# A change to a kernel

A Trainium2 kernel in Tile. Each change is traced through the code before it is run; then its result is given, and at the end why.

## The inputs

From the reference program:

~~~python
D_MODEL = 1024
BATCH = 1
SEQ = 512
DEPTH = 1
CTX_LEN = 256
GRID_W = 64
CHUNK = 128
ROWS_PER_CHUNK = CHUNK // GRID_W
EPS = 1e-6
SSD_HEAD_DIM = 64
SSD_HEADS = D_MODEL // SSD_HEAD_DIM
SSD_WIDTH = SSD_HEADS * SSD_HEAD_DIM
SSD_GROUPS = 4
SSD_STATE = 128
SSD_CONV = 3
DT_MIN = 0.001
DT_MAX = 0.1
GN = SSD_GROUPS * SSD_STATE
N_XBC = SSD_WIDTH + 2 * GN
N_SCAN = N_XBC + 2 * SSD_HEADS
MLP_WIDTH = D_MODEL
MLP_GROUP_DIM = 128
MLP_GROUPS = MLP_WIDTH // MLP_GROUP_DIM
N_IN = N_SCAN + SSD_WIDTH + 2 * MLP_WIDTH + 2 * D_MODEL
N_EXPERTS = 16
EXPERT_FF = D_MODEL
CAPACITY_FACTOR = 2
kernel_name = 'hybrid_ssd_gmlp_ecmoe_dit_prefix'
_first_inputs = setup_inputs
_narrow_inputs = setup_inputs
~~~

The reference program's inputs, by name, type and shape:

~~~text
x: float32 [1, 512, 1024]
c: float32 [1, 1024]
ctx: float32 [1, 256, 1024]
c_ctx: float32 [1024]
ada_w: float32 [1, 1024, 6144]
ada_b: float32 [1, 6144]
norm1_w: float32 [1, 1024]
norm2_w: float32 [1, 1024]
w_in: float32 [1, 1024, 7200]
conv_w: float32 [1, 3, 2048]
conv_b: float32 [1, 2048]
dt_bias: float32 [1, 2, 16]
a_log: float32 [1, 2, 16]
d_skip: float32 [1, 16]
ssd_norm_w: float32 [1, 1024]
sgu_ln_w: float32 [1, 1024]
sgu_ln_b: float32 [1, 1024]
w_s: float32 [1, 8, 128, 128]
b_s: float32 [1, 8, 128]
w_pa: float32 [1, 1024, 1024]
w_pb: float32 [1, 1024, 1024]
w_o: float32 [1, 1024, 1024]
router_w: float32 [1, 1024, 16]
w_gate: float32 [1, 16, 1024, 1024]
w_up: float32 [1, 16, 1024, 1024]
w_down: float32 [1, 16, 1024, 1024]
final_norm_w: float32 [1024]
~~~

## The kernel

This version passes the check below. Parts that the changes do not touch are left out, as marked.

~~~python
from contextlib import ExitStack, nullcontext
import concourse.bass as bass
import concourse.tile as tile
from concourse import mybir
from concourse._compat import with_exitstack
F32 = mybir.dt.float32
F32R = mybir.dt.float32r
BF = mybir.dt.bfloat16
I32 = mybir.dt.int32
I16 = mybir.dt.int16
AF = mybir.ActivationFunctionType
OP = mybir.AluOpType
PSUM = bass.MemoryType.PSUM
DRAM = bass.MemoryType.DRAM
EPS = 1e-6
GELU_C = 0.7978845608028654
GELU_K = 0.044715
NT = 4
NK = 8
NG = 4
NE = 16
NF = 6
NW = 6
AHEAD = 3
SEGB, RBB, EB, GQB = 2, 2, 2, 1
LAST = ((0, 512), (512, 768), (768, 1024))
ONACT = (1, 3)
@with_exitstack
def tile_backbone(
    ctx: ExitStack,
    tc: tile.TileContext,
    x, c, ctx_tok, c_ctx, ada_w, ada_b, norm1_w, norm2_w, w_in, conv_w, conv_b, dt_bias, a_log,
    d_skip, ssd_norm_w, sgu_ln_w, sgu_ln_b, w_s, b_s, w_pa, w_pb, w_o, router_w,
    w_gate, w_up, w_down, final_norm_w, out,
):
    nc = tc.nc
    V, S, G, T = nc.vector, nc.scalar, nc.gpsimd, nc.tensor
    load = nc.sync.dma_start
    def dram(t, off, ap):
        return bass.AP(tensor=t.tensor, offset=t.offset + off, ap=ap)
    def row_bc(t, off=0, n=1024):
        return dram(t, off, [[0, 128], [1, n]])
    xr, outr = x.rearrange("b s d -> (b s) d"), out.rearrange("b s d -> (b s) d")
    cr = ctx_tok.rearrange("b s d -> (b s) d")
    W = w_in.rearrange("l k n -> (l k) n")
    ADA = ada_w.rearrange("l k n -> (l k) n")
    con = ctx.enter_context(tc.tile_pool(name="con", bufs=1))
    wp = ctx.enter_context(tc.tile_pool(name="wp", bufs=2))
    big = ctx.enter_context(tc.tile_pool(name="big", bufs=2))
    es_s = ExitStack()
    sp = es_s.enter_context(tc.tile_pool(name="sp", bufs=2))
    drp = ctx.enter_context(tc.tile_pool(name="drp", bufs=1, space=DRAM))
    es_mid, es_hl, es_xm, es_xmc = ExitStack(), ExitStack(), ExitStack(), ExitStack()
    mid = es_mid.enter_context(tc.tile_pool(name="mid", bufs=1, side="right"))
    hl = es_hl.enter_context(tc.tile_pool(name="hl", bufs=2, side="right"))
    xmp = es_xm.enter_context(tc.tile_pool(name="xmp", bufs=1, side="right"))
    xcp = es_xmc.enter_context(tc.tile_pool(name="xcp", bufs=1, side="right"))
    def wtile():
        return wp.tile([128, 2048], F32, name="w")
    def split(hi, lo, src, lo_eng=None):
        S.copy(hi, src)
        (lo_eng or V).tensor_sub(lo, src, hi.bitcast(F32))
    def wsplit(hi, lo, src, lo_eng=None):
        with tc.high_priority():
            split(hi, lo, src, lo_eng)
    jp = sp.tile([128, 128], I32, bufs=1)
    G.iota(jp, pattern=[[1, 128]], base=0, channel_multiplier=-1)
    ident = con.tile([128, 128], F32)
    V.tensor_scalar(ident, jp, 0.0, None, op0=OP.is_equal)
    vr = sp.tile([128, 128], F32, bufs=1)
    def rows(r0, t, off, n, way=nc.gpsimd):
        way.dma_start(vr[r0:r0 + n, :], dram(t, off, [[128, n], [1, 128]]))
# ... lines 73 to 76 left out
    xt = big.tile([128, NT, 1024], F32, name="F")
# ... lines 78 to 84 left out
    CW, CB, SNW, LNW, LNB = 40, 88, 104, 112, 120
    le = sp.tile([128, 128], F32, bufs=1)
    ge = sp.tile([128, 128], F32, bufs=1)
    lt = sp.tile([128, 128], F32, bufs=1)
    gt = sp.tile([128, 128], F32, bufs=1)
    ones = mid.tile([128, 128], F32)
    identr = mid.tile([128, 128], F32R)
# ... lines 92 to 97 left out
    jm = sp.tile([128, 32], I32, bufs=1)
    G.iota(jm, pattern=[[1, 32]], base=128, channel_multiplier=-1)
    V.tensor_scalar(jm, jm, 31, None, op0=OP.bitwise_and)
    sel32 = con.tile([128, 32], F32)
    V.tensor_scalar(sel32, jm, 0.0, None, op0=OP.is_equal)
    i16 = con.tile([16, 16], BF)
    V.tensor_scalar(i16, jm[:16, :16], 0.0, None, op0=OP.is_equal)
    alog = sp.tile([128, 32], F32, bufs=1)
    nc.gpsimd.dma_start(alog, row_bc(a_log, 0, 32))
    dtb = sp.tile([128, 1], F32, bufs=1)
    G.memset(dtb, 0.0)
    nc.gpsimd.dma_start(dtb[0:32, :], dram(dt_bias, 0, [[1, 32], [1, 1]]))
    dsk = sp.tile([128, NK], F32, bufs=1)
    dskr = sp.tile([128, 2 * NK], F32, bufs=1)
    nc.gpsimd.dma_start(dskr, row_bc(d_skip, 0, 2 * NK))
    for s in range(2):
        g = slice(64 * s, 64 * s + 64)
        G.tensor_copy(dsk[g, :], dskr[g, :].rearrange("p (k s) -> p s k", s=2)[:, s, :])
    def rsqrt(o, v, scr, n):
        a, y = scr
        V.tensor_scalar(a.bitcast(I32), v.bitcast(I32), 1, None, op0=OP.logical_shift_right)
        V.tensor_scalar(y.bitcast(I32), a.bitcast(I32), -1.0, float(0x5F3759DF), op0=OP.mult, op1=OP.add)
        V.tensor_mul(a, y, y)
        V.tensor_mul(a, a, v)
        V.scalar_tensor_tensor(a, a, -10.0 / 3, a, op0=OP.add, op1=OP.mult)
        V.scalar_tensor_tensor(y, a, 5.0, y, op0=OP.add, op1=OP.mult)
        V.tensor_mul(a, y, y)
        V.scalar_tensor_tensor(a, a, -0.5 * 0.375 ** 3, v, op0=OP.mult, op1=OP.mult)
        V.scalar_tensor_tensor(o, a, 1.5 * 0.375, y, op0=OP.add, op1=OP.mult)
    def conv(pl, pc, m, dl, dc):
        w0, w1, w2 = (hv[:, CW + 16 * k + m:CW + 16 * k + m + 1] for k in range(3))
        b = hv[:, CB + m:CB + m + 1]
        for p, k, d in ((pl, 512, dl), (pc, 256, dc)):
            if p is None:
                continue
            tm = sp.tile([128, 512], F32, name="tm")[:, :k]
            S.activation(tm, p, AF.Identity, bias=b, scale=w1)
            V.scalar_tensor_tensor(tm[:, 1:k], p[:, 0:k - 1], w0, tm[:, 1:k], op0=OP.mult, op1=OP.add)
            V.scalar_tensor_tensor(tm[:, 0:k - 1], p[:, 1:k], w2, tm[:, 0:k - 1], op0=OP.mult, op1=OP.add)
            S.activation(d, tm, AF.Tanh)
            V.scalar_tensor_tensor(d, d, 1.0, tm, op0=OP.add, op1=OP.mult)
    es_p = ExitStack()
    ps = es_p.enter_context(tc.tile_pool(name="ps", bufs=4, space=PSUM))
    def acc():
        return ps.tile([128, 512], F32, name="acc")
    def aux():
        return ps.tile([128, 512], F32, name="aux")
    with tc.tile_pool(name="st", bufs=2) as st:
        vc = mid.tile([128, 128], F32)
        hv = sp.tile([128, 128], F32, bufs=1)
        pv = aux()
        T.transpose(pv[:, :40], vr[:40, :], ident[:40, :40])
        V.tensor_copy(vc[:, :40], pv[:, :40])
        V.tensor_scalar(hv[:, :40], vc[:, :40], 0.5, None, op0=OP.mult)
        adc = sp.tile([128, NK], F32, bufs=1)
        V.tensor_scalar(adc, vc[:, 32:40], 1.0, None, op0=OP.add)
        scp = mid.tile([128, NK, 32], F32)
        V.memset(scp, 0.0)
        th = st.tile([128, 16], F32)
        S.activation(th, hv[:, 0:16], AF.Tanh)
        for s in range(2):
            V.scalar_tensor_tensor(scp[:, :, s], th[:, 8 * s:8 * s + 8], 1.0, hv[:, 8 * s:8 * s + 8],
                                   op0=OP.add, op1=OP.mult)
        aw, wr = {}, {}
        def load_ada(kt):
            aw[kt] = wtile() if kt % 2 else st.tile([128, 2048], F32, name="aw", bufs=1)
            a4 = aw[kt].rearrange("p (k s j) -> p k s j", k=NK, s=2)
            for s in range(2):
                load(a4[:, :, s, :], dram(ADA, s * 1024 + kt * 128, [[6144, 128], [6144 * 128, NK], [1, 128]]))
        def load_g0(kt):
            wr[kt] = st.tile([128, 512], F32, name="w0", bufs=AHEAD)
            r = slice(kt * 128, kt * 128 + 128)
            load(wr[kt][:, 0:256], W[r, 0:256])
            load(wr[kt][:, 256:384], W[r, 1024:1152])
            load(wr[kt][:, 384:512], W[r, 1536:1664])
        ct = st.tile([128, 4096], F32, bufs=1)
# ... lines 174 to 180 left out
        ss = st.tile([128, 6], F32)
        rr = st.tile([128, 6], F32)
        sc1 = st.tile([128, 6], F32)
        sc2 = st.tile([128, 6], F32)
        toks = [xt[:, t, :] for t in range(NT)] + [ct[:, t * 1024:(t + 1) * 1024] for t in range(2)]
        junk = st.tile([128, 1024], BF, bufs=1)
        for grp in ((0, 4), (4, 6)):
# ... lines 188 to 192 left out
            for t in range(*grp):
                if t in ONACT:
                    S.activation(toks[t], toks[t], AF.Copy, scale=rr[:, t:t + 1])
                else:
                    V.tensor_scalar(toks[t], toks[t], rr[:, t:t + 1], None, op0=OP.mult)
        mod = sp.tile([128, NK, 4], F32, bufs=1)
        def gemv(kt):
# ... lines 200 to 204 left out
            ar = st.tile([128, 256], F32, name="ar")
            V.tensor_copy(ar, p[:, :256])
            p = aux()
            for s in range(2):
                T.matmul(p[:, 2 * s:2 * s + 2], ar[:, s * 128:(s + 1) * 128], sel32[:, 0:2], start=True, stop=True)
            V.tensor_scalar(mod[:, kt, 0:2], p[:, 0:2], vc[:, 24 + kt:25 + kt], None, op0=OP.add)
            V.tensor_scalar(mod[:, kt, 2:4], p[:, 2:4], adc[:, kt:kt + 1], vc[:, 16 + kt:17 + kt],
                            op0=OP.add, op1=OP.mult)
            if kt + AHEAD < NK:
                load_ada(kt + AHEAD)
        gemv(0)
        xT = big.tile([128, NK, 512], F32, name="F")
        cT = ct[:, 2048:].rearrange("p (k t) -> p k t", k=NK)
        for kt in range(NK):
            p = aux()
            for t in range(NT):
                T.transpose(p[:, t * 128:(t + 1) * 128], xt[:, t, kt * 128:(kt + 1) * 128], ident)
            S.copy(xT[:, kt, :], p)
        for k2 in range(NK // 2):
            p = aux()
            for j in range(2):
                for t in range(2):
                    T.transpose(p[:, (2 * j + t) * 128:(2 * j + t + 1) * 128],
                                ct[:, t * 1024 + (2 * k2 + j) * 128:t * 1024 + (2 * k2 + j + 1) * 128], ident)
            V.tensor_copy(cT[:, 2 * k2:2 * k2 + 2, :], p)
        xmh = xmp.tile([128, NK, 512], F32R, name="xmh")
        xml = xmp.tile([128, NK, 512], F32R, name="xml")
        xch = xcp.tile([128, NK, 256], F32R)
        xcl = xcp.tile([128, NK, 256], F32R)
        acc0 = [acc() for _ in range(4)]
        accc = [aux() for _ in range(2)]
        cslot = [accc[0][:, 0:256], accc[1][:, 0:256], accc[0][:, 256:512]]
        def modulate(kt):
            if kt + AHEAD < NK:
                load_g0(kt + AHEAD)
            wh = hl.tile([128, 1024], F32R, name="wh")[:, :512]
            wl = hl.tile([128, 1024], F32R, name="wl")[:, :512]
            split(wh, wl, wr[kt])
            V.tensor_scalar(xT[:, kt, :], xT[:, kt, :], mod[:, kt, 2:3], mod[:, kt, 0:1], op0=OP.mult, op1=OP.add)
            split(xmh[:, kt, :], xml[:, kt, :], xT[:, kt, :])
            V.tensor_scalar(cT[:, kt, :], cT[:, kt, :], mod[:, kt, 3:4], mod[:, kt, 1:2], op0=OP.mult, op1=OP.add)
            split(xch[:, kt, :], xcl[:, kt, :], cT[:, kt, :])
            return wh, wl
        def project0(kt, wh, wl):
            st_, sp_ = kt == 0, kt == NK - 1
            for b in range(4):
                bs = slice(b * 128, (b + 1) * 128)
                T.matmul(acc0[b], wh[:, bs], xmh[:, kt, :], start=st_, stop=False)
                T.matmul(acc0[b], wh[:, bs], xml[:, kt, :], start=False, stop=False)
                T.matmul(acc0[b], wl[:, bs], xmh[:, kt, :], start=False, stop=sp_)
            for b in range(3):
                bs = slice(b * 128, (b + 1) * 128)
                first = st_ and b < 2
                T.matmul(cslot[b], wh[:, bs], xch[:, kt, :], start=first, stop=False, skip_group_check=True)
                T.matmul(cslot[b], wh[:, bs], xcl[:, kt, :], start=False, stop=False, skip_group_check=True)
                T.matmul(cslot[b], wl[:, bs], xch[:, kt, :], start=False, stop=sp_, skip_group_check=True)
        pv = aux()
        T.transpose(pv[:, :128], vr, ident)
        V.tensor_copy(vc[:, 40:], pv[:, 40:128])
# ... lines 264 to 273 left out
        y = big.tile([128, NK, 512], F32, name="F")
        grp = {}
        def new_group(g):
            grp[g] = dict(
                BT=sp.tile([128, 512], F32, name="BT"), CT=sp.tile([128, 512], F32, name="CT"),
                xk=sp.tile([128, NT, 256], F32, name="xk"), bk=sp.tile([128, NT, 128], F32, name="bk"),
                xck=sp.tile([128, 2, 256], F32, name="xck"), bck=sp.tile([128, 2, 128], F32, name="bck"))
            return grp[g]
        def to_tokens(src, csrc, dst, cdst):
            p = aux()
            for t in range(NT):
                T.transpose(p[:, t * 128:(t + 1) * 128], src[:, t * 128:(t + 1) * 128], ident)
            S.copy(dst, p.rearrange("p (t n) -> p t n", t=NT))
            p = aux()
            for t in range(2):
                T.transpose(p[:, t * 128:(t + 1) * 128], csrc[:, t * 128:(t + 1) * 128], ident)
            V.tensor_copy(cdst, p[:, :256].rearrange("p (t n) -> p t n", t=2))
        def finish(g, kind, pl, pc):
            d = grp[g]
            m = (2 * g, 2 * g + 1, 8 + g, 12 + g)[kind]
            dl = (y[:, 2 * g, :], y[:, 2 * g + 1, :], d["BT"], d["CT"])[kind]
            cx = sp.tile([128, 256], F32, name="cx") if kind < 3 else None
            conv(pl, pc, m, dl, cx)
            if kind < 2:
                cs = slice(kind * 128, kind * 128 + 128)
                to_tokens(dl, cx, d["xk"][:, :, cs], d["xck"][:, :, cs])
            elif kind == 2:
                to_tokens(dl, cx, d["bk"], d["bck"])
        new_group(0)
        for b in range(4):
            finish(0, b, acc0[b], cslot[b] if b < 3 else None)
    es_d = ExitStack()
    sd = es_d.enter_context(tc.tile_pool(name="sd", bufs=2))
    def hl_tile(a, b):
        return [hl.tile([128, 1024], F32R, name=n)[:, :a * b].rearrange("p (a b) -> p a b", a=a) for n in ("wh", "wl")]
    def block(p, wh, wl, rh, rl):
        for kt in range(NK):
            T.matmul(p, wh[:, kt, :], rh[:, kt, :], start=kt == 0, stop=False)
            T.matmul(p, wh[:, kt, :], rl[:, kt, :], start=False, stop=False)
            T.matmul(p, wl[:, kt, :], rh[:, kt, :], start=False, stop=kt == NK - 1)
    def w_cols(src, c0, n):
        return dram(src, c0, [[src.shape[1], 128], [128 * src.shape[1], NK], [1, n]])
    scr = sd.tile([128, 2, 512], F32, name="seg", bufs=SEGB).rearrange("p a b -> p (a b)")
    dtw = scr[:, :256].rearrange("p (k n) -> p k n", k=NK)
    load(dtw, w_cols(W, 2048, 32))
    scr = sd.tile([128, 2, 512], F32, name="seg", bufs=SEGB).rearrange("p a b -> p (a b)")
    dth = scr[:, :768]
    for o, n, parts in ((0, 512, (xT,)), (512, 256, (xch.bitcast(F32), xcl.bitcast(F32)))):
        p = acc()[:, :n]
        ops = [(k, a) for k in (0, 4) for a in parts]
        for i, (k, a) in enumerate(ops):
            for q in range(4):
                T.matmul(p[32 * q:32 * q + 32, :], dtw[:, k + q, :], a[:, k + q, :],
                         start=i == 0, stop=i == len(ops) - 1)
        V.tensor_scalar(dth[:, o:o + n], p, dtb[:, 0:1], None, op0=OP.add)
    p = aux()
    for t in range(6):
        T.matmul(p[:, 32 * t:32 * t + 32], dth[:, 128 * t:128 * t + 128], sel32, start=True, stop=True)
    dt = sp.tile([128, 6, 32], F32, bufs=1)
    dA = sp.tile([128, 6, 32], F32, bufs=1)
    w2 = sp.tile([128, 6, 32], F32, bufs=1)
    cd = sp.tile([128, 6, 32], F32, bufs=1)
    cum = sp.tile([128, NT, 32], F32, bufs=1)
    scr = sd.tile([128, 2, 512], F32, name="seg", bufs=SEGB).rearrange("p a b -> p (a b)")
# ... lines 338 to 368 left out
    scr = sd.tile([128, 2, 512], F32, name="seg", bufs=SEGB)
    V.tensor_scalar(scr[:32, 0, :], p[:32, :], -1.0, None, op0=OP.mult)
    cumd = drp.tile([32, 512], F32)
    load(cumd, scr[:32, 0, :])
    def cum_rows(m):
        rf = sd.tile([128, 2, 512], F32, name="seg", bufs=SEGB)
        rb = sd.tile([128, 2, 512], F32, name="rb", bufs=RBB)
# ... lines 376 to 378 left out
        E = []
        for s in range(2):
            e = sd.tile([128, 512], F32, name=f"E{s}", bufs=EB)
# ... lines 382 to 387 left out
    def bc4(a, n):
        return a[:, :, :, None].to_broadcast([128, a.shape[1], 4, n])
    def ssd_group(g):
# ... lines 391 to 396 left out
        H = []
        for s in range(2):
            hs = slice(16 * s + 4 * g, 16 * s + 4 * g + 4)
            xw = sd.tile([128, NT, 256], F32, name="xw")
# ... lines 401 to 405 left out
            hin = sd.tile([128, NT, 256], F32, name="hin")
            H.append(hin)
            def cdb(t):
                return cd[:, t, hs, None].to_broadcast([128, 4, 64])
            def h4(a):
                return a.rearrange("p (h q) -> p h q", h=4)
            i0, o0 = (0, 1) if s == 0 else (1, 0)
            first = 0 if s == 0 else 3
            V.tensor_mul(h4(hin[:, first, :]), h4(p[:, i0, :]), cdb(4 + o0))
            V.tensor_add(hin[:, first, :], hin[:, first, :], p[:, o0, :])
            xw = sd.tile([128, NT, 256], F32, name="xw")
            t0 = 0 if s == 0 else 1
            G.tensor_mul(xw[:, 0:3].rearrange("p t (h q) -> p t h q", h=4),
                         d["xk"][:, t0:t0 + 3].rearrange("p t (h q) -> p t h q", h=4), bc4(w2[:, t0:t0 + 3, hs], 64))
            order = (0, 1, 2) if s == 0 else (3, 2, 1)
            p = None
            for k, t in enumerate(order):
                if k != 1:
                    p = aux().rearrange("p (t n) -> p t n", t=2)
                j = k % 2 if k < 2 else 0
                T.matmul(p[:, k % 2, :], d["bk"][:, t, :], xw[:, t - t0, :], start=True, stop=True)
                if k == 0:
                    continue
                for kk in ((0, 1) if k == 1 else (2,)):
                    tt = order[kk]
                    nx = tt + 1 if s == 0 else tt - 1
                    V.tensor_mul(h4(hin[:, nx, :]), h4(hin[:, tt, :]), cdb(tt))
                    V.tensor_add(hin[:, nx, :], hin[:, nx, :], p[:, kk % 2, :])
            yield
        cbm = []
        for s, mask in enumerate((le, ge)):
            q = sd.tile([128, 512], F32, name=f"cb{s}", bufs=1)
# ... lines 438 to 440 left out
        for b in range(2):
# ... lines 442 to 445 left out
            gq = sd.tile([128, 2, 512], F32, name="gq", bufs=GQB)
# ... lines 447 to 477 left out
    def steps(gen, n):
        for _ in range(n):
            next(gen, None)
    def group_weights():
        for g in range(1, NG):
            for part in range(2):
                w = wtile().rearrange("p (k n) -> p k n", k=NK)
                if part == 0:
                    load(w, w_cols(W, 256 * g, 256))
                else:
                    load(w[:, :, 0:128], w_cols(W, 1024 + 128 * g, 128))
                    load(w[:, :, 128:256], w_cols(W, 1536 + 128 * g, 128))
                for b in range(2):
                    wh, wl = hl_tile(NK, 128)
                    wsplit(wh, wl, w[:, :, b * 128:(b + 1) * 128], G if part and b else None)
                    yield g, 2 * part + b, wh, wl
    def ahead(gen):
        cur = next(gen)
        for n in gen:
            yield cur
            cur = n
        yield cur
    scans = ssd_group(0)
    for g, kind, wh, wl in ahead(group_weights()):
        if kind == 0:
            new_group(g)
        pl = acc()
        block(pl, wh, wl, xmh, xml)
        pc = None
        if kind < 3:
            pc = acc()[:, :256]
            block(pc, wh, wl, xch, xcl)
        finish(g, kind, pl, pc)
        steps(scans, 3)
        if kind == 3:
            steps(scans, 99)
            scans = ssd_group(g)
    def token_major(src, n0, lh, ll, evac, cuts):
        def weights():
            for c0, c1 in cuts:
                n = c1 - c0
                nk, half_ = 2048 // n, 1024 // n
                for k0 in range(0, NK, half_):
                    if k0 % nk == 0:
                        w = wtile().rearrange("p (k n) -> p k n", k=nk)
                        load(w, dram(src, n0 + c0 + 128 * k0 * src.shape[1],
                                     [[src.shape[1], 128], [128 * src.shape[1], nk], [1, n]]))
                    wh, wl = hl_tile(half_, n)
                    wsplit(wh, wl, w[:, k0 % nk:k0 % nk + half_, :])
                    yield c0, c1, k0, half_, wh, wl
        for c0, c1, k0, nk, wh, wl in ahead(weights()):
            if k0 == 0:
                pp = [acc()[:, :c1 - c0] for _ in range(NT)]
            for t in range(NT):
                for k in range(nk):
                    kt = k0 + k
                    a = slice(128 * t, 128 * t + 128)
                    T.matmul(pp[t], lh[:, kt, a], wh[:, k, :], start=kt == 0, stop=False)
                    T.matmul(pp[t], ll[:, kt, a], wh[:, k, :], start=False, stop=False)
                    T.matmul(pp[t], lh[:, kt, a], wl[:, k, :], start=False, stop=kt == NK - 1)
                if k0 + nk == NK:
                    evac(c0, c1, t, pp[t])
            yield c1 if k0 + nk == NK else None
    def gelu2(o, p, a):
        S.activation(a, p, AF.Square)
        V.scalar_tensor_tensor(a, a, 1.0 / GELU_K, p, op0=OP.add, op1=OP.mult)
        S.activation(o, a, AF.Tanh, scale=GELU_C * GELU_K)
        V.scalar_tensor_tensor(o, o, 1.0, p, op0=OP.add, op1=OP.mult)
    vt = big.tile([128, NT, 1024], F32, name="F")
    bn = sp.tile([128, NT, 2, 6], F32, bufs=1)
    def v_out(c0, c1, t, p):
        gelu2(vt[:, t, c0:c1], p, sp.tile([128, 512], F32, name="tm"))
        V.bn_stats(bn[:, t, c0 // 512, :], vt[:, t, c0:c1])
    for _ in token_major(W, 4128, xmh, xml, v_out, ((0, 512), (512, 1024))):
        steps(scans, 2)
    steps(scans, 99)
    mv = sp.tile([128, NT, 2], F32, bufs=1)
    r4 = sp.tile([128, 3, NT], F32, bufs=1)
    vv = sp.tile([128, NT], F32, bufs=1)
# ... lines 557 to 560 left out
    for t in range(NT):
        V.tensor_scalar(vt[:, t, :], vt[:, t, :], mv[:, t, 0:1], r4[:, 0, t:t + 1], op0=OP.subtract, op1=OP.mult)
    es_d.close()
    es_s.close()
    es_xmc.close()
    exw = [w_gate.rearrange("l e k n -> (l e k) n"), w_up.rearrange("l e k n -> (l e k) n"),
           w_down.rearrange("l e k n -> (l e k) n")]
    def expert_slots():
        while True:
            for _ in range(5):
                yield first()
            for _ in range(NW):
                yield etile()
            for _ in range(2):
                yield wtile()
            for _ in range(NF):
                yield ep.tile([128, 2048], F32, name="f", bufs=NF)
    def expert_pieces():
        slots = expert_slots()
        for pr in range(NE // 2):
# ... lines 581 to 584 left out
            for m, k, nk, c0, c1 in cuts:
                for e in (2 * pr, 2 * pr + 1):
                    w = next(slots)
                    w = w[:, :nk * (c1 - c0)]
                    off = (e * 1024 + k * 128) * 1024 + c0
                    if c1 - c0 == 1024:
                        load(w, dram(exw[m], off, [[2048, 128], [1, 2048]]))
                    else:
                        for kp in range(nk // 2):
                            load(w.rearrange("p (k i n) -> p k i n", i=2, k=nk // 2)[:, kp],
# ... lines 595 to 598 left out
    def fetch(n):
        while len(queue) < n:
            w = next(pieces, None)
            if w is None:
                return
            queue.append(w)
    def piece():
        fetch(1)
        w = queue.pop(0)
        fetch(6 + NW + NF)
        return w
    e0 = ctx.enter_context(tc.tile_pool(name="e0", bufs=5))
    def first():
        return e0.tile([128, 2048], F32, name="e")
    tabs, sums, stage = first(), first(), first()
    es_g = ExitStack()
    gp = es_g.enter_context(tc.tile_pool(name="gp", bufs=2))
    def tmp(name, n=512):
        return gp.tile([128, 512], F32, name=name)[:, :n]
    def R(name):
        return gp.tile([128, NK, 512], F32R, name=name, bufs=1)
    def cols(src, c0):
        w = None
        for m in range(NK):
            if m % 2 == 0:
                w = wtile().rearrange("p (k n) -> p k n", k=NK)
                load(w, w_cols(src, c0 + 128 * m, 256))
            wh, wl = hl_tile(NK, 128)
            wsplit(wh, wl, w[:, :, 128 * (m % 2):128 * (m % 2) + 128])
            yield m, wh, wl
    modd = drp.tile([4, 1024], F32)
    def modulation(i):
        a = sums[:, :1024]
        for k in range(NK):
# ... lines 633 to 635 left out
            if k == 0:
                V.tensor_scalar(a, w, sc, None, op0=OP.mult)
            else:
                V.scalar_tensor_tensor(a, w, sc, a, op0=OP.mult, op1=OP.add)
            yield
# ... lines 641 to 649 left out
    def modulations():
        for i in (2, 3, 4, 5):
            yield from modulation(i)
# ... lines 653 to 672 left out
    for m, wh, wl in ahead(cols(W, 3104)):
        pu = acc()
        block(pu, wh, wl, xmh, xml)
        ut = tmp("t2")
# ... lines 677 to 688 left out
    mb = big.tile([128, NK, 512], F32, name="F")
    def pairs(ga_, wa):
        for (m, gh, gl), w in zip(ga_, wa):
            yield m, True, gh, gl
            yield m, False, w[1], w[2]
    for m, is_gate, wh, wl in ahead(pairs(cols(W, 6176), cols(w_pb.rearrange("l k n -> (l k) n"), 0))):
        p = acc()
        if is_gate:
            block(p, wh, wl, xmh, xml)
            tb = tmp("t0")
            S.activation(tb, p, AF.Tanh, scale=0.5)
        else:
            block(p, wh, wl, sgh, sgl)
            V.scalar_tensor_tensor(mb[:, m, :], tb, 1.0, p, op0=OP.add, op1=OP.mult)
        steps(mods, 1)
    ga = gp.tile([128, NK, 512], F32, bufs=1)
    for m, wh, wl in ahead(cols(W, 2080)):
        pz = acc()
        block(pz, wh, wl, xmh, xml)
        a = tmp("t0")
# ... lines 709 to 712 left out
        if m % 2 == 0:
            S.activation(b, y[:, m, :], AF.Square)
        else:
            S.activation(a, y[:, m, :], AF.Square)
            G.tensor_add(b, b, a)
# ... lines 718 to 726 left out
    rh = gp.tile([128, 512], F32R, bufs=1)
    rl = gp.tile([128, 512], F32R, bufs=1)
    split(rh, rl, r2)
    for m, wh, wl in ahead(cols(W, 5152)):
        p = acc()
        block(p, wh, wl, xmh, xml)
        S.activation(ga[:, m, :], p, AF.Tanh, scale=0.5)
# ... lines 734 to 743 left out
    x2 = big.tile([128, NT, 1024], F32, name="F")
    for t in range(NT):
        load(x2[:, t, :], xr[t * 128:(t + 1) * 128, :])
    mgh = xmp.tile([128, NK, 512], F32R, name="xmh")
    mgl = xmp.tile([128, NK, 512], F32R, name="xml")
    for m, wh, wl in ahead(cols(w_pa.rearrange("l k n -> (l k) n"), 0)):
        p = acc()
        block(p, wh, wl, sdh, sdl)
        a = tmp("t0")
        V.scalar_tensor_tensor(a, ga[:, m, :], 1.0, p, op0=OP.add, op1=OP.mult)
        V.tensor_add(a, a, mb[:, m, :])
        split(mgh[:, m, :], mgl[:, m, :], a)
    es_g.close()
    rp = ctx.enter_context(tc.tile_pool(name="rp", bufs=1))
    ew = ctx.enter_context(tc.tile_pool(name="ew", bufs=NW))
    def etile():
        return ew.tile([128, 2048], F32, name="e")
    def half(name, n=512):
        return rp.tile([128, 512], F32, name=name)[:, :n]
    def full(name, bufs=1):
        return rp.tile([128, 1024], F32, name=name, bufs=bufs)
# ... lines 765 to 771 left out
    mcol = rp.tile([128, 32], F32, bufs=1)
    rw = mid.tile([128, 256], F32, name="rw").rearrange("p (k n) -> p k n", k=NK)
# ... lines 774 to 777 left out
    rwl = rp.tile([128, 2, 16], F32, bufs=1)
    lshift = rp.tile([128, 16], F32, bufs=1)
    def alternate(a, i):
        return a.rearrange("p (n i) -> p i n", i=2)[:, i, :]
    def router_weights():
        p = aux()
        for i in range(2):
            T.transpose(p[:, 12 * i:12 * i + 12], alternate(mrow[:12, 0:256], i), ident[:12, :12])
        T.transpose(p[:, 24:32], mrow[:8, 256:384], ident[:8, :8])
        V.tensor_copy(mcol[:, 0:24].rearrange("p (k i) -> p i k", i=2), p[:, 0:24].rearrange("p (i k) -> p i k", i=2))
        V.tensor_copy(mcol[:, 24:32], p[:, 24:32])
        V.scalar_tensor_tensor(mcol[:, 8:16], mcol[:, 8:16], 1.0, mcol[:, 16:24], op0=OP.add, op1=OP.mult)
    def router_shift():
        p = aux()
        for k in range(NK):
            g = slice(32 * (k % 4), 32 * (k % 4) + 32)
            T.matmul(p[g, 0:1], rw[:, k, :], mcol[:, k:k + 1], start=k < 4, stop=k > 3)
        a = half("t0", 1)
        V.tensor_copy(a, p[:, 0:1])
        p = aux()
        T.matmul(p[:, 0:16], a.to_broadcast([128, 128]), sel32[:, 0:16], start=True, stop=True)
        V.tensor_copy(lshift, p[:, 0:16])
        V.tensor_mul(rw, rw, mcol[:, 8:16, None].to_broadcast([128, NK, 32]))
    places = rp.tile([128, 64], I16, bufs=1)
    G.iota(places, pattern=[[1, 64]], base=1, channel_multiplier=0)
    h = big.tile([128, NT, 1024], F32, name="F")
    ssq = rp.tile([128, NT, 4], F32, bufs=1)
    def residual(c0, c1, t, p):
        for c in range(c0, c1, 256):
            nb, cs, ps_ = c // 256, slice(c, c + 256), slice(c - c0, c - c0 + 256)
            a = half(("t0", "ya")[t % 2], 256)
            V.tensor_mul(a, p[:, ps_], g1b[:, cs])
            V.tensor_add(h[:, t, cs], a, x2[:, t, cs])
            S.activation(a, h[:, t, cs], AF.Square, accum_out=ssq[:, t, nb:nb + 1])
    pl, pt = aux(), aux()
    def logits(nb):
        at = full("m1").rearrange("p (k n) -> p k n", k=2)
        for k in (2 * nb, 2 * nb + 1):
            p = aux()
            for t in range(NT):
                T.transpose(p[:, 128 * t:128 * t + 128], alternate(h[:, t, 256 * nb:256 * nb + 256], k % 2), ident)
            if k == NK - 1:
                V.tensor_copy(at[:, k % 2, :], p)
            else:
                S.copy(at[:, k % 2, :], p)
        for k in (2 * nb, 2 * nb + 1):
            if nb == 3:
                for t in range(NT):
                    T.matmul(pt[:, 16 * t:16 * t + 16], at[:, k % 2, 128 * t:128 * t + 128], rwl[:, k % 2, :],
                             start=False, stop=k == NK - 1, skip_group_check=True)
            else:
                g = slice(32 * (k % 4), 32 * (k % 4) + 32)
                T.matmul(pl[g, :], rw[:, k, :], at[:, k % 2, :], start=nb < 2, stop=k in (2, 3, 4, 5))
        if nb == 2:
            a = half("t0")
            S.copy(a, pl)
            for t in range(NT):
                T.matmul(pt[:, 16 * t:16 * t + 16], a[:, 128 * t:128 * t + 128], sel32[:, 0:16],
                         start=t == 0, stop=False, skip_group_check=True)
    done = 0
    for i, end in enumerate(token_major(w_o.rearrange("l k n -> (l k) n"), 0, mgh, mgl, residual,
                                        ((0, 512), (512, 768), (768, 1024)))):
        if i == 0:
# ... lines 841 to 849 left out
        elif i > 3:
            while done < ready_:
                logits(done)
                done += 1
        ready_ = end // 256 if end else done
    while done < 4:
        logits(done)
        done += 1
    es_xm.close()
    es_hl.close()
    es_mid.close()
    ep = ctx.enter_context(tc.tile_pool(name="ep", bufs=2, side="right"))
    fetch(7 + NW + NF)
    aff = rp.tile([128, NT, 16], F32, name="aff")
    rst = rp.tile([128, 8, NT], F32, name="rst")
# ... lines 865 to 868 left out
    for t in range(NT):
        V.scalar_tensor_tensor(aff[:, t, :], pt[:, 16 * t:16 * t + 16], q[1][:, t:t + 1], lshift,
                               op0=OP.mult, op1=OP.add)
    def paired(a):
        return a.rearrange("p (n i) -> p i n", i=2)
    def tiled(a):
        return a.rearrange("p (i n) -> p i n", i=2)
    def bc16(a):
        return a[:, :, None].to_broadcast([128, NT, 16])
    V.tensor_reduce(q[4], aff, axis=mybir.AxisListType.X, op=OP.max)
    V.tensor_sub(aff, aff, bc16(q[4]))
    def normed(t):
        tc.keep_in_program_order(S.activation(tiled(x2[:, t, :]), paired(h[:, t, :]), AF.Copy, scale=q[1][:, t:t + 1]))
# ... lines 882 to 889 left out
    V.scalar_tensor_tensor(av, aff[:, :, 0:2], 2.0 ** 100, q[6][:, :, None].to_broadcast([128, NT, 2]),
                           op0=OP.mult, op1=OP.mult)
    V.tensor_mul(aff, aff, bc16(q[6]))
    def matmul(*a, **k):
        return tc.keep_in_program_order(T.matmul(*a, **k))
    def transpose(*a):
        return tc.keep_in_program_order(T.transpose(*a))
    def block_of(k):
        return slice(512 * (k % 2) + 128 * (k // 2), 512 * (k % 2) + 128 * (k // 2) + 128)
    def places_in(o, ks):
        n = ks.shape[1]
        V.tensor_tensor(o.rearrange("p t (e s) -> p t e s", e=2), ks[:, :, :, None].to_broadcast([128, n, 2, 64]),
                        places[:, None, None, :].to_broadcast([128, n, 2, 64]), op=OP.is_equal)
    idle_ = acc()
    for i in range(3):
        matmul(idle_[:, :256], ident, g1b[:, :256], start=True, stop=True)
    rows_ = [acc() for _ in range(2)]
    for e in range(2):
        for t in range(NT):
            transpose(rows_[e][:, 128 * t:128 * t + 128], av[:, t, e:e + 1].to_broadcast([128, 128]), ident)
    p, scores = acc(), half("ya")[:16, :]
    for t in range(NT):
        transpose(p[:16, 128 * t:128 * t + 128], aff[:, t, :], ident)
    S.copy(scores, p[:16, :])
    for i in range(3):
        matmul(idle_[:, :256], ident, g1b[:, :256], start=True, stop=True)
    junk = half("t0").bitcast(BF)[:, :512]
    ot = ep.tile([128, NT, 128], F32, name="ot", bufs=2)
    pp = [aux() for _ in range(2)]
    for t in range(NT):
        for e in range(2):
            V.scalar_tensor_tensor(junk, rows_[e], av[:, t, e:e + 1], before[:, 384 - 128 * t:896 - 128 * t],
                                   op0=OP.subtract, op1=OP.is_gt, accum_out=rank[:, t, e:e + 1])
        places_in(ot[:, t:t + 1, :], rank[:, t:t + 1, :])
        for k in range(NK):
            matmul(pp[k // 4][:, 128 * (k % 4):128 * (k % 4) + 128], x2[:, t, block_of(k)], ot[:, t, :],
                   start=t == 0 and k % 4 == 0, stop=t == NT - 1, skip_group_check=True)
    def modulate_tokens(xt_, k, p):
        S.activation(xt_[:, k, :], p[:, 128 * (k % 4):128 * (k % 4) + 128], AF.Identity, scale=mcol[:, 8 + k:9 + k],
                     bias=mcol[:, k:k + 1])
    def tokens():
        return full("m1").rearrange("p (k n) -> p k n", k=NK)
    xg = tokens()
    for k in range(NK):
        modulate_tokens(xg, k, pp[k // 4])
    es_p.close()
    pw = ctx.enter_context(tc.tile_pool(name="pw", bufs=2, space=PSUM))
    g2k = full("m0")
    load(g2k, modd[3:4, :].to_broadcast([128, 1024]))
    def pick(ks):
        ot = ep.tile([128, NT, 128], F32, name="ot", bufs=2)
        places_in(ot, ks)
        return ot
    p = pw.tile([128, 512], F32, name="x")
    for i in range(2):
        pw.tile([128, 512], F32, name=f"pd{i}", bufs=1)
    work = half("t1")[:16, :]
    best = mcol[:16, 16:24]
    V.max(best, scores)
    V.match_replace(work, best, scores, -1.0)
    for i in range(7):
        V.max(best, work)
        V.match_replace(work, best, work, -1.0)
    cc = half("t0")[:16, :].bitcast(BF)
    count, chosen = cc[:, :512], cc[:, 512:]
    V.tensor_scalar(chosen, work, 0.0, None, op0=OP.is_lt)
    V.tensor_tensor_scan(count, chosen, chosen, 0.0, op0=OP.add, op1=OP.max)
    slott = rp.tile([128, NT, 16], F32, bufs=1)
    def places_of():
        p = pw.tile([128, 512], F32, name="x")
        for k, a in enumerate((chosen, count)):
            for t in range(NT):
                matmul(p[:, 64 * k + 16 * t:64 * k + 16 * t + 16], a[:, 128 * t:128 * t + 128], i16,
                         start=True, stop=True)
        st_ = slott.rearrange("p t e -> p (t e)")
        S.copy(st_, p[:, :64])
        V.tensor_mul(st_, st_, p[:, 64:128])
    def route(pr, ot):
        p = pw.tile([128, 512], F32, name="x")
        for t in range(NT):
            matmul(p[:, 0:2], ot[:, t, :], aff[:, t, 2 * pr:2 * pr + 2], start=t == 0, stop=t == NT - 1)
        gi = ep.tile([128, 1], F32, name="gi")
        for e in range(2):
            V.tensor_scalar(gi[64 * e:64 * e + 64, :], p[64 * e:64 * e + 64, e:e + 1], 0.5, None, op0=OP.mult)
        p = pw.tile([128, 512], F32, name="x")
        for t in range(NT):
            transpose(p[:, 128 * t:128 * t + 128], ot[:, t, :], ident)
        oh = ep.tile([128, 512], F32R, name="ot", bufs=2)
        S.copy(oh, p)
        return oh, gi
    def channels(xt_, ot, hf):
        p = pw.tile([128, 512], F32, name=f"pg{hf}", bufs=1)
        for k in range(4 * hf, 4 * hf + 4):
            for t in range(NT):
                matmul(p[:, 128 * (k % 4):128 * (k % 4) + 128], x2[:, t, block_of(k)], ot[:, t, :],
                       start=t == 0, stop=t == NT - 1)
        for k in range(4 * hf, 4 * hf + 4):
            modulate_tokens(xt_, k, p)
    def project(name, op, between=lambda kt: None, kts=range(NK)):
        p = [pw.tile([128, 512], F32, name=f"{name}{hf}", bufs=1) for hf in range(2)]
        for kt in kts:
            w = [piece() for _ in range(2)] if kt % 2 == 0 else w
            for hf in range(2):
                for e in range(2):
                    matmul(p[hf][64 * e:64 * e + 64, :], op[:, kt, 64 * e:64 * e + 64],
                           w[e][:, kt % 2, 512 * hf:512 * hf + 512], start=kt == 0, stop=kt == NK - 1,
                           skip_group_check=len(kts) < NK)
            between(kt)
        return p
    fin = rp.tile([128, 8, NT], F32, name="rst")
    q = [fin[:, k, :] for k in range(8)]
    def halves_of(hi, lo, c0, a):
        split(hi, lo, a)
        return c0, hi, lo
    def four_banks():
        return [pw.tile([128, 512], F32, name="x") for _ in range(2)] + \
               [pw.tile([128, 512], F32, name=f"pd{i}", bufs=1) for i in range(2)]
    def to_their_tokens(oh, ys):
        for c0, hi, lo in ys:
            pp = four_banks()
            for t in range(NT):
                o = oh[:, 128 * t:128 * t + 128]
                matmul(pp[t], o, hi, start=True, stop=False)
                matmul(pp[t], o, lo, start=False, stop=True)
            for t in range(NT):
                V.tensor_add(h[:, t, c0:c0 + 512], h[:, t, c0:c0 + 512], pp[t])
            yield
    behind_ = iter(())
    def beside_gate(kt):
        if pr == 0 and kt == 6:
            places_of()
        if kt in (2, 5):
            steps(behind_, 1)
    for pr in range(NE // 2):
# ... lines 1024 to 1040 left out
        for hf in range(2):
            b = gs[hf]
            p = pw.tile([128, 512], F32, name="x")
# ... lines 1044 to 1047 left out
        if not last:
            channels(xg, ot, 1)
        def evac(name, c0, c1, pd):
            a = half(name, c1 - c0)
            V.scalar_tensor_tensor(a, pd, gi[:, 0:1], g2k[:, c0:c1], op0=OP.mult, op1=OP.mult)
            return a
        def rest(pd, c0, c1):
            w = [piece() for _ in range(2)]
            p = pd[c0 // 512][:, c0 % 512:c0 % 512 + c1 - c0]
            for kt in range(4, NK):
                for e in range(2):
                    matmul(p[64 * e:64 * e + 64, :], ht[:, kt, 64 * e:64 * e + 64], w[e][:, kt - 4, :], start=False,
                           stop=kt == NK - 1, skip_group_check=True)
            return evac("t0" if c0 < 768 else "t1", c0, c1, p)
        def add(i, t, p, c0, c1):
            hc, j = h[:, t, c0:c1], junk[:, 512 * (t % 2):512 * (t % 2) + c1 - c0]
            tc.keep_in_program_order(V.tensor_add(hc, hc, p))
            if i == 2 and t % 2:
                j = half("t0", c1 - c0)
                tc.keep_in_program_order(V.scalar_tensor_tensor(j, hc, 1.0, hc, op0=OP.mult, op1=OP.mult,
                                                                accum_out=q[i][:, t:t + 1]))
            else:
                tc.keep_in_program_order(S.activation(j, hc, AF.Square, accum_out=q[i][:, t:t + 1]))
        if last:
            junk = full("m1")
            pd = project("pd", ht, kts=range(4))
            a0, a1, a2 = LAST
            _, ah, al = halves_of(rp.tile([128, 512], F32R, name="t1"), rp.tile([128, 512], F32R, name="ya"), 0,
                                  rest(pd, *a0))
            b = rest(pd, *a1)
            y2 = ep.tile([128, 512], F32R, name="ot", bufs=2)
            _, bh, bl = halves_of(y2[:, 0:256], y2[:, 256:512], 512, b)
            pp = [pw.tile([128, 512], F32, name="x") for _ in range(2)] + \
                 [pw.tile([128, 512], F32, name=f"pu{hf}", bufs=1) for hf in range(2)]
            for t in range(NT):
                o = oh[:, 128 * t:128 * t + 128]
                matmul(pp[t], o, ah, start=True, stop=False)
                matmul(pp[t], o, al, start=False, stop=True)
            for t in range(NT):
                add(0, t, pp[t], *a0)
            c = rest(pd, *a2)
            pp = [pw.tile([128, 512], F32, name="x") for _ in range(2)]
            pp = [pp[t // 2][:, 256 * (t % 2):256 * (t % 2) + 256] for t in range(NT)]
            for t in range(NT):
                o = oh[:, 128 * t:128 * t + 128]
                matmul(pp[t], o, bh, start=True, stop=False)
                matmul(pp[t], o, bl, start=False, stop=True)
            pc = [pw.tile([128, 512], F32, name=n, bufs=1)[:, :256] for n in ("pu0", "pu1", "pd0", "pd1")]
            for t in range(NT):
                matmul(pc[t], oh[:, 128 * t:128 * t + 128].bitcast(F32), c, start=True, stop=True)
            fnw = [pw.tile([128, 512], F32, name=f"pg{hf}", bufs=1) for hf in range(2)]
# ... lines 1099 to 1101 left out
            for t in range(NT):
                add(1, t, pp[t], *a1)
            for t in range(NT):
                add(2, t, pc[t], *a2)
# ... lines 1106 to 1108 left out
            continue
        pd = project("pd", ht)
        ya = halves_of(rp.tile([128, 512], F32R, name="t1"), rp.tile([128, 512], F32R, name="ya"), 0,
                       evac("t0", 0, 512, pd[0]))
        y2 = rp.tile([128, 1024], F32R, name="m2", bufs=1)
        yb = halves_of(y2[:, :512], y2[:, 512:], 512, evac("t0", 512, 1024, pd[1]))
        behind_ = to_their_tokens(oh, (ya, yb))
    rsqrt(q[5], q[2], (q[6], q[7]), NT)
# ... lines 1117 to 1121 left out
_INS = ['x', 'c', 'ctx', 'c_ctx', 'ada_w', 'ada_b', 'norm1_w', 'norm2_w', 'w_in', 'conv_w', 'conv_b', 'dt_bias',
        'a_log', 'd_skip', 'ssd_norm_w', 'sgu_ln_w', 'sgu_ln_b', 'w_s', 'b_s', 'w_pa', 'w_pb', 'w_o', 'router_w',
        'w_gate', 'w_up', 'w_down', 'final_norm_w']
_OUTS = [((1, 512, 1024), 'float32')]
def kernel(**inputs):
    import numpy as _np
    import concourse.bacc as _bacc
    import concourse.tile as _tile
    from concourse import mybir as _mybir
    from concourse.bass_utils import run_bass_kernel_spmd as _run
    nc = _bacc.Bacc("TRN2", target_bir_lowering=False, num_devices=1)
    arrays, args = {}, []
    for name in _INS:
        a = _np.ascontiguousarray(inputs[name])
        arrays[f"in_{name}_dram"] = a
        args.append(nc.dram_tensor(f"in_{name}_dram", a.shape, _mybir.dt.from_np(a.dtype), kind="ExternalInput").ap())
    for i, (shape, dtype) in enumerate(_OUTS):
        dt = _mybir.dt.from_np(_np.dtype(dtype))
        args.append(nc.dram_tensor(f"out_{i}_dram", shape, dt, kind="ExternalOutput").ap())
# ... lines 1141 to 1146 left out
~~~

## The check

Each version is built for the chip and then run in the instruction-level simulator with its race detector on. The run must end, and the outputs must be finite and agree with the reference within bounds. A version can fail by a data race, a semaphore race, a deadlock, NaN or inf, wrong values, a read of memory that it has not written, or a refusal by the build. The simulator fills memory that was never written with NaN and refuses most reads of bytes that still belong to an earlier tile. Tile gives a tile its slot at its first write; tiles of one tag take their slots in the order in which the code first writes them, while other ready work may be reordered; a deadlock over slots is found when the kernel is built.

## Change 1, to the kernel above

~~~diff
--- before.py
+++ after.py
@@ -1,3 +1,4 @@
+import itertools
 from contextlib import ExitStack, nullcontext
 import concourse.bass as bass
 import concourse.tile as tile
@@ -136,12 +137,15 @@
             V.scalar_tensor_tensor(tm[:, 0:k - 1], p[:, 1:k], w2, tm[:, 0:k - 1], op0=OP.mult, op1=OP.add)
             S.activation(d, tm, AF.Tanh)
             V.scalar_tensor_tensor(d, d, 1.0, tm, op0=OP.add, op1=OP.mult)
-    es_p = ExitStack()
-    ps = es_p.enter_context(tc.tile_pool(name="ps", bufs=4, space=PSUM))
+    pw = ctx.enter_context(tc.tile_pool(name="pw", bufs=2, space=PSUM))
+    def bank(n):
+        return pw.tile([128, 512], F32, name=n, bufs=2 if n == "x" else 1)
+    accs = itertools.cycle(("pg0", "pg1", "pu0", "pu1"))
+    auxs = itertools.cycle(("x", "pd0", "x", "pd1"))
     def acc():
-        return ps.tile([128, 512], F32, name="acc")
+        return bank(next(accs))
     def aux():
-        return ps.tile([128, 512], F32, name="aux")
+        return bank(next(auxs))
     with tc.tile_pool(name="st", bufs=2) as st:
         vc = mid.tile([128, 128], F32)
         hv = sp.tile([128, 128], F32, bufs=1)
@@ -232,7 +236,8 @@
         xch = xcp.tile([128, NK, 256], F32R)
         xcl = xcp.tile([128, NK, 256], F32R)
         acc0 = [acc() for _ in range(4)]
-        accc = [aux() for _ in range(2)]
+        accc = [bank(f"pd{i}") for i in range(2)]
+        auxs = itertools.cycle(("x",))
         cslot = [accc[0][:, 0:256], accc[1][:, 0:256], accc[0][:, 256:512]]
         def modulate(kt):
             if kt + AHEAD < NK:
@@ -303,6 +308,7 @@
         for b in range(4):
             finish(0, b, acc0[b], cslot[b] if b < 3 else None)
     es_d = ExitStack()
+    auxs = itertools.cycle(("x", "pd0", "x", "pd1"))
     sd = es_d.enter_context(tc.tile_pool(name="sd", bufs=2))
     def hl_tile(a, b):
         return [hl.tile([128, 1024], F32R, name=n)[:, :a * b].rearrange("p (a b) -> p a b", a=a) for n in ("wh", "wl")]
@@ -809,7 +815,8 @@
             V.tensor_mul(a, p[:, ps_], g1b[:, cs])
             V.tensor_add(h[:, t, cs], a, x2[:, t, cs])
             S.activation(a, h[:, t, cs], AF.Square, accum_out=ssq[:, t, nb:nb + 1])
-    pl, pt = aux(), aux()
+    pl, pt = bank("pd0"), bank("pd1")
+    auxs = itertools.cycle(("x",))
     def logits(nb):
         at = full("m1").rearrange("p (k n) -> p k n", k=2)
         for k in (2 * nb, 2 * nb + 1):
@@ -915,7 +922,7 @@
         matmul(idle_[:, :256], ident, g1b[:, :256], start=True, stop=True)
     junk = half("t0").bitcast(BF)[:, :512]
     ot = ep.tile([128, NT, 128], F32, name="ot", bufs=2)
-    pp = [aux() for _ in range(2)]
+    pp = [bank("pd0"), bank("pd1")]
     for t in range(NT):
         for e in range(2):
             V.scalar_tensor_tensor(junk, rows_[e], av[:, t, e:e + 1], before[:, 384 - 128 * t:896 - 128 * t],
@@ -932,17 +939,12 @@
     xg = tokens()
     for k in range(NK):
         modulate_tokens(xg, k, pp[k // 4])
-    es_p.close()
-    pw = ctx.enter_context(tc.tile_pool(name="pw", bufs=2, space=PSUM))
     g2k = full("m0")
     load(g2k, modd[3:4, :].to_broadcast([128, 1024]))
     def pick(ks):
         ot = ep.tile([128, NT, 128], F32, name="ot", bufs=2)
         places_in(ot, ks)
         return ot
-    p = pw.tile([128, 512], F32, name="x")
-    for i in range(2):
-        pw.tile([128, 512], F32, name=f"pd{i}", bufs=1)
     work = half("t1")[:16, :]
     best = mcol[:16, 16:24]
     V.max(best, scores)
~~~

### Trace

1. The diff, hunk by hunk.
 - `import itertools` is added at module level.
 - The PSUM pool `ps` (tags `acc` and `aux`, four buffers each) gives way to `pw`, opened early on `ctx`. Tag `x` has two buffers; `pg0/1`, `pu0/1` and `pd0/1` have one each. `acc()` cycles over pg0, pg1, pu0, pu1; `aux()` cycles over x, pd0, x, pd1.
 - `accc` becomes pd0 and pd1, and `auxs` becomes x only.
 - After the `st` block, `auxs` returns to the four-entry cycle.
 - `pl, pt` become pd0 and pd1, and `auxs` becomes x only again.
 - The gather's `pp` becomes pd0 and pd1.
 - `es_p.close()`, the second opening of `pw` and three unwritten placeholder tiles go away.

2. Space. Each tile is [128, 512] F32, 2048 bytes per partition, one bank. x takes 2 banks, pg 2, pu 2 and pd 2, together 8. The Trainium skill's PSUM page gives 8 banks per partition, so the total fits exactly if no other PSUM pool is open. The printed second opening of `pw` is removed, so it does not add 8 more.

3. Do the closures see the reassigned iterators? `auxs = itertools.cycle(("x",))` stands in the body of `tile_backbone`, inside a `with`, which makes no scope. `aux()` evaluates `next(auxs)` at call time from the enclosing cell, so it gets the current iterator. `bank`, `accs` and `auxs` are bound before the first `pv = aux()`. The later `pw.tile(... name="x")` uses the pool default of 2, which agrees with `bufs=2 if n == "x" else 1`; the other later tiles pass `bufs=1`.

4. A four-tile ring against a fixed cycle. The old tag let the new tile take any free slot. With the cycle, pd0 and pd1 come every fourth call, so such a call needs the slot of call n-4, while an x call takes whichever of its two slots is free. Could a tile be held across four further calls of the same helper? That could be a slot deadlock, so every long holder needs a look.

5. Start. `pv` is x and is read by `V.tensor_copy(vc[:, :40], ...)`. `gemv` takes a `p`, copies it to `ar`, then takes a second `p` read by two V ops. Its accumulation lines are partly left out. The `xT` loop has 8 calls, each written by four transposes and read by one `S.copy` before the next; the `cT` loop has 4 such calls. None is held longer than its trip.

6. First group. `acc0` is four consecutive `acc()` calls, which cover pg0, pg1, pu0, pu1 once each whatever the phase. They live until `finish(0, b, ...)`. No printed `acc()` call falls between. `accc` is pd0 and pd1, live until `finish(0, 2)`. Would an `aux()` inside hit pd0? `auxs` is x only: `gemv(kt)`, `pv` and the two tiles of `to_tokens` all take x, each read before the next but one. Earlier pd0/pd1 tiles from the transposes have their reads earlier in the code, so their release does not depend on `accc`.

7. Accumulation in those banks. `first = st_ and b < 2`: at kt=0, b=0 clears bank pd0 and b=1 clears pd1. b=2 writes pd0 columns 256:512 with start False onto cleared bits and overwrites. At kt=3 and kt=7 all three add. The bank-wide clear matches the PSUM page, and columns of b=0 and b=2 are disjoint. `accc[0]` and `accc[1]` are still separate banks.

8. After the `st` block the cycle restarts at x. pd0 and pd1 were last read by `conv` in `finish(0, 0..2)`, already written in the code. The `dth` loop takes two `acc()` tiles, each read by one V op. The following `p = aux()` is used in lines left out.

9. Group loop. For kinds 0 to 2 `pl` and `pc` are two consecutive `acc()` calls, kind 3 takes one; 7 per group. `conv` reads both before the next block is emitted, so at most two live, and the fourth earlier is free. `finish` calls `aux()` twice for kinds 0 to 2. In `ssd_group` the printed order loop takes `p` at k=0, uses it at k=1, takes another at k=2, and reads all halves before `yield`. Does the generator hold an aux tile over a yield elsewhere? Those lines are left out; nothing printed shows it.

10. `token_major`. `pp` is four `acc()` tiles, all four tags once. For cut (0,512), half_=2 gives k0=0,2,4,6; evacuation comes at k0=6. The next cut writes the same four tags only after four `evac` reads in code order. For the 256-wide cuts k0=0,4. No printed `acc()` is called by work stepped between. The later `block` loops hold one `acc()` at a time; `rsqrt` and `gelu2` take none.

11. Router. `pl` is pd0 and `pt` is pd1. `router_weights` and `router_shift` each read one `p` before taking the next, on x. `logits(nb)` takes two x tiles, each written by four transposes and copied to `at` before the matmuls. At nb=0..2 `pl` accumulates; at nb=2 `S.copy(a, pl)` reads it, and `pt` starts with `start=t == 0`, clearing pd1 only. At nb=3 `pt` adds. `x` never meets the held tiles, so two buffers suffice.

12. Expert entry. `idle_`, `rows_[0]`, `rows_[1]` and `p` are four consecutive `acc()` calls, hence four distinct tags; the second `idle_` matmuls write a tile whose slot no one else claimed. If the phase were off by two, the set would still be distinct. The earlier owners are `residual` tiles already evacuated.

13. `pp` on pd0/pd1: is `pt` still needed when `pp[1]` is first written? `aff` reads `pt` in the loop `V.scalar_tensor_tensor(aff[:, t, :], pt...`, before the gather in code, and the gather itself depends on `aff` through `av`. So the release precedes, with no cycle even though `matmul` is kept in program order. `start=t == 0 and k % 4 == 0` clears each new bank once; k=1..3 overwrite, t=1..3 add.

14. Removed close. It gave a wait for all `ps` users before `pw` tiles. What orders them now? Same-tag release does: `channels` on pg0/pg1 follows the V reads of `rows_` or the copy to `scores`; `project("pd")` and `four_banks` follow `modulate_tokens(xg, k, pp[k // 4])`; `places_of` and `route` take x after earlier x readers. The removed placeholders held no data, and printed users rebind `p` themselves. Lines 1024 to 1040 are left out, but nothing printed reads the deleted `p`.

15. Operands keep their shapes, dtypes and engines; PSUM is still written by T and read by V and S only. `pw` on `ctx` outlives `ep`, `rp` and `ew`, and no SBUF address is altered by it.

16. Weighing. No certain fault appears on any traced path. The riskiest change is the fixed cycle, where a tile held over four `aux()` calls could block. The printed long holders are taken out by `accc = [bank(f"pd{i}") ...]` and `pl, pt = bank("pd0"), bank("pd1")`, each with `auxs = itertools.cycle(("x",))`. What remains is an aux tile held in the omitted part of `ssd_group`, which could surface as a build deadlock. The forecast is a pass.

Verdict before the run: it passes the check (chance of passing: 87 in 100).

### Result

The version passed the check.

## Why change 1 passed

A near version deadlocked:

~~~text
DeadlockException: Deadlock detected!
Tile pd1_415 (needed by I-416, InstMatmult from kernel.py::213) is waiting for a slot of tag 'pd1' (without tag= or offset=, a tile's tag is its name) of pool 'pw' (bufs=1); all of that tag's slots are held by pd1_311.
Tile ar_572 (needed by I-573, InstTensorCopy from kernel.py::210) is waiting for a slot of tag 'ar' (without tag= or offset=, a tile's tag is its name) of pool 'st' (bufs=2); all of that tag's slots are held by ar_413, ar_521.
[cut]
~~~

From that version to this one:

~~~diff
--- before.py
+++ after.py
@@ -237,5 +237,6 @@
         xcl = xcp.tile([128, NK, 256], F32R)
         acc0 = [acc() for _ in range(4)]
-        accc = [aux() for _ in range(2)]
+        accc = [bank(f"pd{i}") for i in range(2)]
+        auxs = itertools.cycle(("x",))
         cslot = [accc[0][:, 0:256], accc[1][:, 0:256], accc[0][:, 256:512]]
         def modulate(kt):
@@ -308,4 +309,5 @@
             finish(0, b, acc0[b], cslot[b] if b < 3 else None)
     es_d = ExitStack()
+    auxs = itertools.cycle(("x", "pd0", "x", "pd1"))
     sd = es_d.enter_context(tc.tile_pool(name="sd", bufs=2))
     def hl_tile(a, b):
~~~

`accc` is the easiest place to break. Its two banks stay live from the first projection until `finish(0, 1, ...)` and `finish(0, 2, ...)` have read them, while `gemv` and `to_tokens` keep calling `aux()`. The code keeps it right with `accc = [bank(f"pd{i}") for i in range(2)]` and then `auxs = itertools.cycle(("x",))`: later `aux()` calls cannot name a held tag.

The near version had `accc = [aux() for _ in range(2)]`, with the cycle still returning to "pd1". The message shows `pd1_415`, needed by I-416, an `InstMatmult`, waiting for the single "pd1" slot held by `pd1_311`. `pd1_311` is likely one of the two `accc` tiles: its release comes only after the projections, and those need `mod`, which the waiting `gemv` matmul feeds. I-416 is likely `T.matmul(p[:, 2 * s:2 * s + 2], ar[...], ...)`, since I-573 is the `InstTensorCopy` into `ar`, blocked because `ar_413` and `ar_521` are held. That second wait follows from the first.

The rule is that a bufs=1 tag admits no second tile until the first is released; it comes from the message. In the kernel before the change, "acc" and "aux" had four interchangeable buffers each, so two held `accc` tiles left two free for short-lived ones.

On a chip. No chip run of this version is shown, and a pass in the simulator leaves that open.

The trace in hindsight. The forecast was right. Step 6 decided it: it asks `Would an aux() inside hit pd0?` and closes on the x-only cycle, the very lines the near version lacks, though it spells out the danger for pd0 and the message names pd1.



Steps 5, 8 and 9 rested partly on left-out lines of `gemv`, of the stretch after `p = aux()`, and of `ssd_group`. The pass settles the doubt in steps 9 and 16: no aux tile there is held in a way that blocks the build.

To carry over. When a PSUM tag with several interchangeable buffers is replaced by a fixed cycle over single-buffer tags, list each tile held across further calls of the helper, and check that the cycle in force during that time never names its tag for a tile that its release depends on.
